# A change to a kernel

A Trainium2 kernel in raw Bass. Each change is traced through the code before it is run; then its result is given, and at the end why.

## The inputs

From the reference program:

~~~python
D_MODEL = 1024
BATCH = 1
SEQ = 1024
DEPTH = 1
DEC_BATCH = 1
DEC_SEQ = 32
PAST_LEN = 256
CHUNK = 64
Q_BLOCK = 128
EPS = 1e-6
DA_HEADS = 4
DA_DK = 64
DA_DV = 2 * DA_DK
DA_QK = DA_HEADS * 2 * DA_DK
DA_WIDTH = DA_HEADS * DA_DV
GLA_HEADS = 4
GLA_DK = 64
GLA_DV = 128
GLA_KW = GLA_HEADS * GLA_DK
GLA_VW = GLA_HEADS * GLA_DV
GLA_GATE_RANK = 16
GLA_TAU = 16.0
IN_SIZES = (DA_QK, DA_QK, DA_WIDTH, DA_WIDTH, GLA_KW, GLA_KW, GLA_VW, GLA_VW, GLA_GATE_RANK, 2 * D_MODEL)
D_IN = sum(IN_SIZES)
kernel_name = "hybrid_diffattn_gla_streaming_step"
_drawn_inputs = setup_inputs
def setup_inputs(seed: int = 0) -> dict:
    key = jax.random.key(seed)
    ks = jax.random.split(key, 20)
    f32 = jnp.float32
    nrm = lambda k, shape, s: (jax.random.normal(k, shape, f32) * s)
    return {
        "x_prompt": nrm(ks[0], (BATCH, SEQ, D_MODEL), 1.0),
        "x_sample": nrm(ks[1], (DEC_BATCH, DEC_SEQ, D_MODEL), 1.0),
        "cache_k": nrm(ks[2], (DEPTH, DEC_BATCH, PAST_LEN, DA_HEADS, 2, DA_DK), 1.0),
        "cache_v": nrm(ks[3], (DEPTH, DEC_BATCH, PAST_LEN, DA_HEADS, DA_DV), 1.0),
        "state_gla": nrm(ks[4], (DEPTH, DEC_BATCH, GLA_HEADS, GLA_DK, GLA_DV), 1.0),
        "norm_in_g": 1.0 + nrm(ks[5], (DEPTH, D_MODEL), 0.02),
        "w_in": nrm(ks[6], (DEPTH, D_MODEL, D_IN), D_MODEL ** -0.5),
        "w_alpha_up": nrm(ks[7], (DEPTH, GLA_GATE_RANK, GLA_KW), GLA_GATE_RANK ** -0.5),
        "b_alpha": nrm(ks[8], (DEPTH, GLA_KW), 0.1),
        "lambda_q1": nrm(ks[9], (DEPTH, DA_DK), 0.1),
        "lambda_k1": nrm(ks[10], (DEPTH, DA_DK), 0.1),
        "lambda_q2": nrm(ks[11], (DEPTH, DA_DK), 0.1),
        "lambda_k2": nrm(ks[12], (DEPTH, DA_DK), 0.1),
        "da_norm_g": 1.0 + nrm(ks[13], (DEPTH, DA_DV), 0.02),
        "gla_norm_g": 1.0 + nrm(ks[14], (DEPTH, GLA_DV), 0.02),
        "w_branch_a": nrm(ks[15], (DEPTH, DA_WIDTH, D_MODEL), DA_WIDTH ** -0.5),
        "w_branch_b": nrm(ks[16], (DEPTH, GLA_VW, D_MODEL), GLA_VW ** -0.5),
        "w_out": nrm(ks[17], (DEPTH, D_MODEL, D_MODEL), D_MODEL ** -0.5),
        "norm_final_g": 1.0 + nrm(ks[18], (D_MODEL,), 0.02),
    }
def setup_inputs(seed=0):
    import zlib
    import numpy as np
    out = dict(_drawn_inputs(seed))
    spreads = {}
    factors = {'lambda_q1': 31.112,
     'lambda_k1': 45.773,
     'lambda_k2': 31.752,
     'da_norm_g': 37.558,
     'gla_norm_g': 30.898,
     'norm_final_g': 8.416,
     'lambda_q2': 8.0}
    for name, (base, spread) in spreads.items():
        noise = np.random.default_rng([zlib.crc32(name.encode()), seed]).standard_normal(out[name].shape)
        drawn = base * np.exp(spread * noise) if base else spread * noise
        out[name] = __import__('jax').numpy.asarray(drawn.astype(out[name].dtype))
    for name, factor in factors.items():
        out[name] = (out[name] * factor).astype(out[name].dtype)
    return out
~~~

## The kernel

This version passes the check below. Parts that the changes do not touch are left out, as marked.

~~~python
from contextlib import ExitStack
import numpy as np
import concourse.bass as bass
from concourse import mybir
D = 1024
SEQ, DEC, PAST = 1024, 32, 256
T = SEQ + DEC
P = 128
KD_ = D // P
TT = SEQ // P
NTT = TT + 1
TH = T // 3
H = 4
DK, DV = 64, 128
GDK, GDV = 64, 128
# ... lines 16 to 19 left out
NLEV = 7
NCO = 3
NFI = NLEV - NCO
MIDL = 4
KC = T + PAST
# ... lines 25 to 27 left out
BIG = -1e30
# ... lines 29 to 32 left out
STEPS = H * NTT
COLS = {"ga": O_GA, "gk": O_GK, "gq": O_GQ, "gv": O_GV, "gg": O_GG, "mg": O_MG,
        "dq": O_DQ, "dk": O_DK, "dv": O_DV, "dg": O_DG}
X_ORDER = """sq0 ms0 xn0 sq1 ms1 sq2 ms2 xn1 xn2 gain hi0 hi1 lo0 xt0,0 xt0,1 xt0,2 xt0,3 lo1 sq3 ms3 unit0,0,0
 xt0,4 xt0,5 xt0,6 xt0,7 sq4 xn3 ms4 sq5 ms5 unit0,0,1 unit1,0,0 xn4 sq6 xn5 ms6 sq7 unit1,0,1
# ... lines 38 to 45 stand in the diff
OINF = 2.0 ** 48
def ntok(i):
    return P if i < TT else DEC
def levels(n):
    return [l for l in range(NLEV) if (64 >> l) < n]
# ... lines 51 to 73 left out
def unit_no(t, th):
    return 2 * th + t if t < 2 else 3 * t + th
def units_done(t):
    return unit_no(t, 2) + 1
def stage_list(tiles):
    at = {(k, i): t for t, (k, i, _) in enumerate(tiles)}
    stages = []
    later, branch, carried = [], [], []
    def whole(kind, i):
        for th in range(3):
# ... lines 84 to 87 left out
    def unit(kind, i, th):
# ... lines 89 to 97 left out
            stages.append(("split", t + 1))
        stages.append(("unit", t, th, 0))
# ... lines 100 to 105 stand in the diff
            elif kind in ("gv", "dv", "dk"):
                later.extend(("tokens", t, q) for q in range(3))
            elif kind == "dq" and i == 0:
                stages.append(("cload", 0))
            elif kind == "mg":
                stages.append(("mgout", t))
                if t == len(tiles) - 1:
                    stages.append(("gate", 1))
                elif t == len(tiles) - 2:
                    stages.append(("gate", 0))
        if t == len(tiles) - 1:
            branch.append(("bsplit", th))
    part = {name: [(k, i, th) for k, i in v for th in range(3)] for name, v in phases().items()}
    def shares(units, weights):
        out, done = [], 0
        for n in range(len(weights)):
            upto = round(len(units) * sum(weights[:n + 1]) / sum(weights))
            out.append(units[done:upto])
            done = upto
# ... lines 125 to 134 left out
    for j in range(2):
# ... lines 136 to 146 left out
        for c in range(NTT):
# ... lines 148 to 156 left out
            stages.append(("gS", j, c))
# ... lines 158 to 163 stand in the diff
    stages.append(("obout",))
    def step(s, units, more=()):
        def at_step(n):
            return divmod(n, NTT) if 0 <= n < STEPS else None
# ... lines 168 to 173 stand in the diff
            stages.append(("aV",) + two)
# ... lines 175 to 177 left out
        for n, u in enumerate(units):
# ... lines 179 to 182 left out
            if n == 0 and now and now[1] == 1:
# ... lines 184 to 189 stand in the diff
        if three:
            stages.append(("aO",) + three)
        if now:
            stages.append(("aC",) + now)
# ... lines 194 to 200 left out
    last = len(b_units) - sum(DRAIN)
    cost = [(u, 2) for u in part["att"]] + [(u, 1) for u in b_units[:last]]
    halves = [u for u, c in cost for _ in range(c)]
    fill, seen = [], set()
    for part_ in shares(halves, [100 - load(s) for s in range(STEPS)]):
        fill.append([u for u in dict.fromkeys(part_) if u not in seen])
        seen.update(part_)
    for s in range(STEPS):
        h, i = divmod(s, NTT)
        if s == NTT:
            stages.append(("obload",))
        if i == 4 and h + 1 < H:
            stages.append(("vload", h + 1))
        more = [("asplit", s - STEPS + 2)] if s >= STEPS - 2 else []
        step(s, fill[s], more)
# ... lines 216 to 233 left out
def hybrid_kernel(nc, a, o):
    F = mybir.dt.float32
    R = mybir.dt.float32r
    ALU = mybir.AluOpType
    ACT = mybir.ActivationFunctionType
    AX = mybir.AxisListType
# ... lines 240 to 246 stand in the diff
    ft_at = {(k, i): t for t, (k, i, _) in enumerate(tiles)}
    bank_of, nth = {}, {}
    users, last, held = [0, 0], 1, None
    for st in stages:
        if st[0] == "gN":
            held = None
        elif st[0] in ("tokens", "la", "gE", "gT", "gS", "gO", "cache", "aX", "aV", "aO"):
# ... lines 254 to 273 left out
    ob_dram = nc.dram_tensor("gla_branch_scratch", (P, H * T), F, kind="Internal").ap()
    ctx = ExitStack()
    with ctx:
        def sem(name):
            return ctx.enter_context(nc.semaphore(name))
        def keep(name, shape, dt=F):
            return ctx.enter_context(nc.sbuf_tensor(name, shape, dt))
# ... lines 281 to 290 left out
        FT = [keep(f"feature_stage{s}", [P, T]) for s in range(NFT)]
        inner = ExitStack()
        OAB = inner.enter_context(nc.sbuf_tensor("branch_out", [P, H, T], F))
        inner.close()
        BLA = keep("da_branch_lo", [P, H, T], R)
        stat = keep("stats", [P, 64])
        sm = keep("softmax_stats", [P, 4, 8])
        def region(build):
            inner = ExitStack()
            got = build(lambda name, shape, dt=F: inner.enter_context(nc.sbuf_tensor(name, shape, dt)))
            inner.close()
            return got
        def region_a(kind):
            inner = ExitStack()
            def al(name, shape, dt=R):
                return inner.enter_context(nc.sbuf_tensor(name, shape, dt))
            if kind == "x":
                got = (al("x_hi", [P, KD_, T]), al("x_lo", [P, KD_, T]))
            elif kind == "gla_branch":
                got = (al("mix_b", [P, KD_, T], F), al("gla_branch_hi", [P, H, T]), al("gla_branch_lo", [P, H, T]))
            else:
                got = (al("mixed_hi", [P, KD_, T]), al("w_out_hi1", [P, KD_, 512]), al("w_out_lo1", [P, KD_, 512]))
            return inner, got
        inner, (MB, BHB, BLB) = region_a("gla_branch")
# ... lines 315 to 319 left out
        rows, gin = region(lambda al: ([al(f"x_rows{s}", [P, D]) for s in range(NTT)],
                                       al("norm_in_rows", [P, D])))
# ... lines 322 to 359 stand in the diff
        MXS = BHA[:, :, :].rearrange("p h t -> p (h t)")[:, 0:KD_ * 2 * DEC].rearrange("p (k b t) -> p k b t", k=KD_, b=2)
        PJ = [ctx.enter_context(nc.psum_tensor(f"proj_bank{s}", [P, 512], F)) for s in range(2)]
        SC = ctx.enter_context(nc.psum_tensor("score_banks", [P, 4, 512], F))
        TB = [ctx.enter_context(nc.psum_tensor(f"turn_bank{b}", [P, 512], F)) for b in range(2)]
# ... lines 364 to 381 left out
        s_unit = sem("unit_done")
        s_uout = sem("unit_out")
        s_silu = sem("silu_done")
        s_mgst = [sem(f"merge_stored{s}") for s in range(NFT)]
# ... lines 386 to 402 left out
        s_gl = sem("level_scores_done")
# ... lines 404 to 410 left out
        s_obst = sem("gla_branch_stored")
# ... lines 412 to 414 left out
        s_sc = sem("scores_done")
        s_nb = sem("minus_max")
        s_ex = sem("probs_written")
# ... lines 418 to 421 left out
        s_ors = sem("da_rstd")
        s_ona = sem("da_normed")
        s_lam = sem("lambda_done")
        s_lame = sem("lambda_exp")
        s_obld = sem("gla_branch_loaded")
        s_bh = sem("gla_branch_hi")
        s_bl = sem("gla_branch_lo")
        s_ah = sem("da_branch_hi")
        s_al = sem("da_branch_lo")
# ... lines 431 to 436 left out
        s_mxh = sem("mixed_hi_written")
# ... lines 438 to 444 stand in the diff
        s_y2 = sem("residual_added")
# ... lines 446 to 455 left out
        def filled(eng, st):
            eng.wait_ge(s_full[bank_of[st]], nth[st])
        def freed(eng, st):
            eng.wait_ge(s_free[bank_of[st]], nth[st])
# ... lines 460 to 513 left out
        def tok(i):
            return slice(P * i, P * i + ntok(i))
# ... lines 516 to 526 left out
        def _(sp):
            def load_w(w):
# ... lines 529 to 531 left out
                if w < NP_:
                    c0 = tiles[w][2]
# ... lines 534 to 540 left out
                src = w_ba if kind == "a" else w_bb
                for e in range(2):
                    c0 = P * (2 * i + e)
# ... lines 544 to 568 left out
            for st in stages:
# ... lines 570 to 593 left out
                elif kind == "obout":
                    freed(sp, ("gT", 1, NTT - 1))
                    sp.wait_ge(s_sout, 128)
                    sp.dma_start(ob_dram, OAB[:, :, :].rearrange("p h t -> p (h t)")).then_inc(s_obst, 16)
                elif kind == "tokens" and st[2] == 2 and tiles[st[1]][0] != "gv":
                    tk, h, _ = tiles[st[1]]
# ... lines 600 to 605 left out
                        dp_, ds_ = dp[0, 0, :, h, :].rearrange("(i p) d -> p i d", p=P), ds[0, 0, :, h, :]
                    rows_ = t_["TM"] if tk == "dk" else t_["V"][h % 2]
                    sp.dma_start(dp_, rows_[:, 0:TT, :]).then_inc(s_tmst, 16)
# ... lines 609 to 615 stand in the diff
                        sp.wait_ge(s_tmst, 32 * 2 * H)
                        for s in range(NFT):
# ... lines 618 to 624 left out
                    sp.dma_start(gates[n % 3], tanh_dram[KD_ * (1 - n // KD_) + n % KD_, :, :]).then_inc(s_tld[n % 3], 16)
                elif kind == "cload":
# ... lines 627 to 635 stand in the diff
                        load_cache_v(0)
                elif kind == "vload":
                    h = st[1]
                    if h >= 2:
                        filled(sp, ("aV", h - 2, NTT - 1))
# ... lines 641 to 653 left out
            for s in range(3):
                sp.wait_ge(s_yst[s], 16 * (3 + (s == TT % 3)))
            sp.wait_ge(s_sout, 128)
# ... lines 657 to 662 stand in the diff
                if i:
                    act.wait_ge(s_xss, i)
                nc.scalar.activation(FT[0][0:n, 0:D], rows[i][0:n, :], ACT.Square,
                                     accum_out=stat[0:n, i:i + 1]).then_inc(s_xss, 1)
            for st in stages:
                kind = st[0]
                b = bank_of.get(st, 0)
                turn, full, free = TB[b], s_full[b], s_free[b]
                if kind == "sq":
                    square_x(st[1])
                elif kind == "xt":
                    q, k = st[1], st[2]
                    b = KD_ * q + k
                    cols = slice(P * XG[q][0], min(P * (XG[q][-1] + 1), T))
# ... lines 677 to 686 left out
                elif kind == "unit" and st[3] == 1:
                    t, th = st[1], st[2]
                    tk, i, _ = tiles[t]
                    u = unit_no(t, th)
                    cols = slice(TH * th, TH * (th + 1))
                    bank = PJ[u % 2][:, 0:TH]
                    if th == 0 and t in ft_no and ft_no[t] >= NFT:
                        old = ft_tiles[ft_no[t] - NFT]
                        ok = tiles[old][0]
                        if ok == "mg":
                            act.wait_ge(s_mgst[ft_no[old] % NFT], 16 * (mg_slot_no[old] + 1))
                        elif ok in ("gg", "dg"):
# ... lines 699 to 712 stand in the diff
                            act.wait_ge(s_gateset, 1)
                        nc.scalar.activation(g["GA"][0:2 * RANK, cols], bank[0:2 * RANK, :], ACT.Copy).then_inc(s_uout, 1)
                    elif tk == "gk":
                        nc.scalar.activation(g["GK"][:, cols], bank, ACT.Copy).then_inc(s_uout, 1)
                    elif tk == "gq":
# ... lines 718 to 725 stand in the diff
                        nc.scalar.activation(FT[ft_no[t] % NFT][:, cols], bank, ACT.Copy).then_inc(s_uout, 1)
                    elif tk == "mg":
                        nc.scalar.activation(FT[ft_no[t] % NFT][:, cols], bank, ACT.Tanh, scale=0.5).then_inc(s_uout, 1)
                    else:
                        nc.scalar.activation(FT[ft_no[t] % NFT][:, cols], bank, ACT.Copy).then_inc(s_uout, 1)
                elif kind == "la":
                    LW = LW9
                    act.wait_ge(s_gconst, 96)
                    nc.scalar.activation(g["GM"][:, :, :], GMF, ACT.Copy).then_inc(s_gm, 1)
# ... lines 735 to 737 left out
                    nc.scalar.activation(LW[:, 0:TT, :], z8, ACT.Abs).then_inc(s_ab, 1)
                    nc.scalar.activation(LW[0:DEC, TT, :], turn[0:DEC, 0:2 * P], ACT.Abs).then_inc(s_ab, 1)
# ... lines 740 to 744 left out
                elif kind == "la3":
# ... lines 746 to 750 left out
                    nc.scalar.activation(g["LAH"][:, :], g["LA"][:, 0, 0:P], ACT.Copy).then_inc(s_lahi, 1)
                elif kind == "tokens":
                    t, q = st[1], st[2]
                    tk, i, _ = tiles[t]
# ... lines 755 to 767 left out
                elif kind == "gE":
# ... lines 769 to 775 left out
                    nc.scalar.activation(g["BC"][:, 0:n], turn[:, 2 * P:2 * P + n], ACT.Copy).then_inc(s_gb, 1)
                    nc.scalar.activation(E[:, NLEV, 0:n], turn[:, 2 * P:2 * P + n], ACT.Exp).then_inc(s_gx, 1)
                    nc.scalar.activation(g["KDT"][k % 2][0:n, :], turn[0:n, 0:P], ACT.Exp).then_inc(s_kx, 1)
                    if k + 1 < 2 * NTT:
                        j2, c2 = divmod(k + 1, NTT)
                        n2 = ntok(c2)
                        nc.scalar.activation(g["LAH"][0:n2, :], g["LA"][0:n2, c2, P * j2:P * j2 + P],
                                             ACT.Copy).then_inc(s_lahi, 1)
# ... lines 784 to 788 left out
                elif kind == "gO":
                    n = ntok(st[2])
                    filled(act, st)
                    if st[1] or st[2]:
                        act.wait_ge(s_gss, 2 * (NTT * st[1] + st[2]))
                    for e in range(2):
                        nc.scalar.activation(g["KSQ"][0:n, e, :], turn[0:n, GDV * e:GDV * (e + 1)], ACT.Square,
                                             accum_out=stat[0:n, 42 + e:43 + e]).then_inc(s_gss, 1)
                elif kind == "bsplit":
# ... lines 798 to 804 stand in the diff
                    freed(act, ("aO", h, upto - 1))
                    nc.scalar.activation(BHA[:, h, t0:t1], OAB[:, h, t0:t1], ACT.Copy).then_inc(s_ah, 1)
                elif kind == "aunit":
# ... lines 808 to 810 left out
                    nc.scalar.activation(MXH[:, f, TH * th:TH * (th + 1)], mixw[v % 2][:, :], ACT.Copy).then_inc(s_mxh, 1)
# ... lines 812 to 818 stand in the diff
                    n, nk = ntok(i), cols_of(i)[1]
                    if s:
                        act.wait_ge(s_a, s)
                    else:
                        freed(act, ("gT", 1, NTT - 1))
                    if s >= 2:
                        h2, i2 = divmod(s - 2, NTT)
                        for q in range(len(groups(len(key_tiles(i2))))):
                            filled(act, ("aX", h2, i2, q))
                    for m in range(2):
                        act.wait_ge(s_nb, 2 * s + m + 1)
                        pm = t_["P0"][s % 2] if m == 0 else t_["P1"]
                        nc.scalar.activation(pm[0:n, 0:nk],
# ... lines 832 to 837 stand in the diff
                    n = ntok(i)
                    if s >= 2:
                        h2, i2 = divmod(s - 2, NTT)
                        filled(act, ("aV", h2, i2))
# ... lines 842 to 846 left out
                    last.then_inc(free, 1)
# ... lines 848 to 854 left out
            nc.scalar.activation(MXS[:, :, 0, :], MXH[:, :, SEQ:T].bitcast(F), ACT.Copy).then_inc(s_mxs, 1)
# ... lines 856 to 863 left out
        def _(pool):
# ... lines 865 to 904 left out
        def _(dve):
            chain = [0]
            def link(ins):
                chain[0] += 1
                ins.then_inc(s_dwork, 1)
                dve.wait_ge(s_dwork, chain[0])
# ... lines 911 to 921 left out
            def mixed_lo(v):
                f, th = divmod(v, 3)
                cols = slice(TH * th, TH * (th + 1))
# ... lines 925 to 930 stand in the diff
                turn, full, free = TB[b], s_full[b], s_free[b]
# ... lines 932 to 942 left out
                elif kind == "xt":
                    q, k = st[1], st[2]
                    b = KD_ * q + k
                    cols = slice(P * XG[q][0], min(P * (XG[q][-1] + 1), T))
                    dve.wait_ge(s_xh, b + 1)
                    nc.vector.scalar_tensor_tensor(out=XL[:, k, cols], in0=SC[:, b % 4, 0:cols.stop - cols.start],
                                                   scalar=gain[:, k:k + 1], in1=XH[:, k, cols].bitcast(F),
                                                   op0=ALU.mult, op1=ALU.subtract).then_inc(s_xl, 1)
# ... lines 951 to 964 left out
                elif kind == "silu":
                    t = st[1]
                    tk, i, _ = tiles[t]
# ... lines 968 to 1003 left out
                    nc.vector.tensor_tensor(g["KDT"][k % 2][0:n, :], g["KDT"][k % 2][0:n, :], turn[0:n, P:2 * P],
                                            ALU.mult).then_inc(free, 1)
# ... lines 1006 to 1021 left out
                elif kind == "gL":
# ... lines 1023 to 1026 left out
                    ML, AT = g["ML"], g["AT"]
# ... lines 1028 to 1074 left out
                elif kind == "gT":
                    j, c = st[1], st[2]
                    n = ntok(c)
                    filled(dve, st)
                    nc.vector.scalar_tensor_tensor(out=OAB[:, 2 * j:2 * j + 2, tok(c)], in0=psum3(turn, 2, n),
                                                   scalar=norm_g[:, 3:4], in1=g["GG"][:, :, tok(c)],
                                                   op0=ALU.mult, op1=ALU.mult).then_inc(free, 1)
# ... lines 1082 to 1088 stand in the diff
                    dve.wait_ge(s_ah, st[1] + 1)
                    nc.vector.tensor_tensor(BLA[:, h, t0:t1], OAB[:, h, t0:t1], BHA[:, h, t0:t1].bitcast(F),
                                            ALU.subtract).then_inc(s_al, 1)
                elif kind == "bunit":
                    f, th = st[1], st[2]
                    u = 3 * f + th
                    cols = slice(TH * th, TH * (th + 1))
# ... lines 1096 to 1099 left out
                elif kind == "aunit":
                    f, th = st[1], st[2]
                    v = 3 * f + th
                    cols = slice(TH * th, TH * (th + 1))
                    dve.wait_ge(s_aunit, v + 1)
                    if v == 0:
                        dve.wait_ge(s_tmst, 32 * 2 * H)
# ... lines 1107 to 1109 left out
                    nc.vector.scalar_tensor_tensor(out=mixw[v % 2][:, :], in0=gates[(KD_ + f) % 3][:, cols], scalar=1.0,
                                                   in1=SC[:, v % 4, 0:TH], op0=ALU.add, op1=ALU.mult).then_inc(s_mixa, 1)
                    dve.wait_ge(s_mixa, v + 1)
                    dve.wait_ge(s_bout, u_last)
                    nc.vector.tensor_tensor(mixw[v % 2][:, :], mixw[v % 2][:, :], MB[:, f, cols], ALU.add).then_inc(s_mix, 1)
                    if v:
                        mixed_lo(v - 1)
                elif kind == "aN":
# ... lines 1118 to 1123 left out
                    nc.vector.tensor_scalar(t_["ONA"][0:n, :], t_["OS"][0:n, :], stat[0:n, 61:62],
                                            stat[0:n, 60:61], ALU.mult, ALU.mult).then_inc(s_ona, 1)
                elif kind == "aS":
                    h, i = st[1], st[2]
                    s, n, nk = NTT * h + i, ntok(i), cols_of(i)[1]
# ... lines 1129 to 1139 stand in the diff
                    mm = sm[0:n, s % 4, :]
                    dve.wait_ge(s_ex, 2 * (s + 1))
                    link(nc.vector.reciprocal(mm[:, 6:8], mm[:, 4:6]))
                    link(nc.vector.tensor_scalar(mm[:, 7:8], mm[:, 7:8], mm[:, 4:5], lam[0:n, 5:6],
# ... lines 1144 to 1147 left out
                elif kind == "aV":
# ... lines 1149 to 1154 left out
                    nc.vector.tensor_scalar(t_["OS"][0:n, :], turn[0:n, 0:DV], sm[0:n, s % 4, 6:7], None,
                                            ALU.mult).then_inc(free, 1)
# ... lines 1157 to 1207 left out
        def _(pe):
# ... lines 1209 to 1212 left out
            for st in stages:
                kind = st[0]
                b = bank_of.get(st, 0)
                turn, full, free = TB[b], s_full[b], s_free[b]
# ... lines 1217 to 1234 left out
                elif kind == "unit":
                    t, th = st[1], st[2]
                    u = unit_no(t, th)
                    cols = slice(TH * th, TH * (th + 1))
                    bank = PJ[u % 2][:, 0:TH]
# ... lines 1240 to 1256 left out
                elif kind == "bunit":
                    f, th = st[1], st[2]
                    u = 3 * f + th
                    cols = slice(TH * th, TH * (th + 1))
# ... lines 1261 to 1271 left out
                elif kind == "aunit":
                    f, th = st[1], st[2]
                    v = 3 * f + th
                    cols = slice(TH * th, TH * (th + 1))
                    w = NP_ + LATE.index(("a", f // 2))
                    pe.wait_ge(s_wlo, w + 1)
                    if v < 4:
                        pe.wait_ge(s_ex, 2 * H * NTT)
                    else:
                        pe.wait_ge(s_mixa, v - 3)
                    for k in range(H):
                        if v < 3:
                            pe.wait_ge(s_al, k + 1 + (th if k == H - 1 else 0))
# ... lines 1285 to 1287 left out
                elif kind in ("rank", "la"):
# ... lines 1289 to 1291 left out
                    elif st[1] == 0:
                        pe.wait_ge(s_uout, units_done(t))
                        pe.wait_ge(s_gconst, 96)
                    for i in XG[st[1] if kind == "rank" else 2]:
                        out = SC[:, i // 2, 2 * P * (i % 2):2 * P * (i % 2 + 1)] if i < TT else turn[0:DEC, 0:2 * P]
                        last = nc.tensor.matmul(out, g["GA"][:, tok(i)], g["WU"][:, :], start=True, stop=True)
                    if kind == "la":
                        last.then_inc(full, 1)
# ... lines 1300 to 1306 stand in the diff
                    last.then_inc(full, 1)
                elif kind == "gE":
# ... lines 1309 to 1318 left out
                    pe.wait_ge(s_uout, units_done(ft_at["gk", j]))
                    nc.tensor.transpose(turn[0:n, P:2 * P], g["GK"][:, tok(c)], ident[:, :]).then_inc(full, 1)
                elif kind == "gL":
# ... lines 1322 to 1328 left out
                    keys = [(k0, min(k0 + 64, n)) for k0 in range(0, n, 64)]
# ... lines 1330 to 1375 left out
                    nc.tensor.matmul(turn[:, 0:2 * GDV], g["KDT"][k % 2][0:n, :], g["GV"][0:n, c, :],
                                     start=True, stop=True).then_inc(full, 1)
# ... lines 1378 to 1385 left out
                elif kind == "cache":
# ... lines 1387 to 1389 left out
                    for e in range(2):
                        last = nc.tensor.transpose(turn[:, P * e:P * (e + 1)], t_["CK"][:, e, :], ident[:, :])
                    last.then_inc(full, 1)
                elif kind == "aS":
                    h, i = st[1], st[2]
# ... lines 1395 to 1423 stand in the diff
                    kt = key_tiles(i)
# ... lines 1425 to 1427 left out
                    for e in gr:
                        c0, w, _ = kt[e]
# ... lines 1430 to 1453 left out
            for i in range(NTT):
                n = ntok(i)
                for e in range(2):
# ... lines 1457 to 1465 left out
                    for k in range(KD_):
                        pe.wait_ge(s_mxl, 3 * k + 1 + min((P * i + n - 1) // TH, 2))
# ... lines 1468 to 1481 left out
def constants():
    s, t = np.arange(P)[:, None], np.arange(P)[None, :]
    sums = np.stack([s <= t, s > t], axis=1).astype(np.float32)
    masks = np.zeros((P, NFI, 64), np.float32)
    coarse = np.eye(P, dtype=np.float32)
    for l in range(NLEV):
        half = 64 >> l
        if l < NCO:
            coarse[(s // (2 * half) == t // (2 * half)) & (s % (2 * half) < half) & (t % (2 * half) >= half)] = 1.0
# ... lines 1491 to 1501 stand in the diff
    nc = _bacc.Bacc("TRN2", target_bir_lowering=False, num_devices=1)
    arrays, aps = {}, {}
    for name, arr in [(n, np.ascontiguousarray(inputs[n])) for n in _INS] + list(constants().items()):
        arrays[f"in_{name}"] = arr
        aps[name] = nc.dram_tensor(f"in_{name}", arr.shape, mybir.dt.from_np(arr.dtype), kind="ExternalInput").ap()
# ... lines 1507 to 1510 left out
~~~

## The check

Each version is built for the chip and then run in the instruction-level simulator with its race detector on. The run must end, and the outputs must be finite and agree with the reference within bounds. A version can fail by a data race, a semaphore race, a deadlock, NaN or inf, wrong values, a read of memory that it has not written, or a refusal by the build. The simulator fills memory that was never written with NaN and refuses most reads of bytes that still belong to an earlier tile. The race detector takes semaphore waits and drains, with what follows from them, as order. Queue order serves between TensorE's matmuls and transposes, except in the row-tile case below; on another engine it does not order a compute instruction's write after an earlier compute instruction's read, whatever the distance. It also counts as data races, when nothing orders them, two engines on one PSUM bank and 32-partition quadrant, reads included; two matmuls from different row tiles of one tiling mode into one bank and quadrant; and two Pool instructions in which different Q7 cores both read or both write the same 16 partitions, the cores being counted from each operand's start partition. A wait on an engine's compute instruction covers its earlier compute instructions. Most reads of SBUF or PSUM bytes last written under another tensor's name are refused, padding included.

## Change 1, to the kernel above

~~~diff
--- before.py
+++ after.py
@@ -38,8 +38,8 @@
  xt1,0 xt1,1 xt1,2 xt1,3 xn6 ms7 sq8 ms8 unit0,1,0 xt1,4 xt1,5 xt1,6 xt1,7 xn7 xn8 unit0,1,1 unit1,1,0
  xt2,0 xt2,1 xt2,2 xt2,3 unit1,1,1 xt2,4 xt2,5 xt2,6 xt2,7 unit0,2,0 unit0,2,1 lam split2 unit1,2,0 rank0 unit1,2,1 rank1"""
 XG = [range(3 * g, 3 * g + 3) for g in range(3)]
-G_KEPT = 2 * 2 * 8 * P + NTT * 2 * GDV + 2 * T + 2 * P + 2 * NLEV * 64 + 3 * 2 * P + 2 * T + NTT * 2 * P + 2 * P + (NLEV + 2) * P + NLEV * 64 + 4 * GDV
-REST = G_KEPT - (3 * T + KC + (NTT + 2) * DV + 3 * SEQ + 2 * TT * P + 3 * DV)
+G_KEPT = 2 * 2 * 8 * P + NTT * 2 * GDV + 2 * T + 2 * P + 2 * NFI * 64 + 2 * 3 * P + 2 * T + NTT * 2 * P + 2 * P + 2 * P + NFI * 64 + 2 * P + 4 * GDV
+REST = G_KEPT - (2 * 4 * P + 3 * T + 2 * KC + (NTT + 2) * DV + 3 * SEQ + 2 * TT * P + 3 * DV)
 OSC = 2.0 ** -40
 OCLAMP = 2.0 ** 60
 LAM_BOUND = 2.0 ** 110
@@ -100,6 +100,8 @@
         if later:
             stages.append(later.pop(0))
         stages.append(("unit", t, th, 1))
+        if kind == "dk":
+            stages.append(("ks", i, th))
         if th == 2:
             if kind in ("gg", "dg"):
                 stages.append(("silu", t))
@@ -158,6 +160,8 @@
             stages.append(("gO", j, c))
     for n, u in enumerate(part["third"]):
         unit(*u)
+        if n == 0:
+            stages.append(("qd", 0, 0))
         if n < 2:
             stages.append(("gN" if n == 0 else "gT", 1, NTT - 1))
     flush()
@@ -168,6 +172,8 @@
         now, one, two, three = (at_step(s - n) for n in range(4))
         if now:
             stages.append(("aS",) + now)
+        if at_step(s + 1):
+            stages.append(("qd",) + at_step(s + 1))
         if three:
             stages.append(("aN",) + three)
         if two:
@@ -184,6 +190,8 @@
                 stages.append(("cache", now[0]))
                 if now[0] + 1 < H:
                     stages.append(("cload", now[0] + 1))
+        if now and now[1] == 1:
+            stages.append(("kc", now[0]))
         stages.extend(more)
         if one and len(groups(len(key_tiles(one[1])))) == 2:
             stages.append(("aX",) + one + (1,))
@@ -240,7 +248,7 @@
     tiles = projection_tiles()
     stages = stage_list(tiles)
     NP_ = len(tiles)
-    ft_tiles = [t for t, (k, _, _) in enumerate(tiles) if k not in ("ga", "gk", "gq", "dq", "dk")]
+    ft_tiles = [t for t, (k, _, _) in enumerate(tiles) if k not in ("ga", "gk", "gq", "dq")]
     ft_no = {t: n for n, t in enumerate(ft_tiles)}
     silu_no = {t: n for n, t in enumerate([t for t in ft_tiles if tiles[t][0] in ("gg", "dg")])}
     NFT = 2
@@ -322,38 +330,39 @@
         g = region(lambda al: dict(
             E=[al(f"decays{s}", [P, 8, P]) for s in range(2)], QE=[al(f"q_decayed{s}", [P, 8, P]) for s in range(2)],
             GV=al("gla_v", [P, NTT, 2 * GDV]), GG=al("gla_gate", [P, 2, T]),
-            KDT=[al(f"k_to_end{s}", [P, P]) for s in range(2)], ML=al("level_scores", [P, 2, NFI, 64]), REST0=al("recurrent_pad0", [P, 2 * NCO * 64]),
+            KDT=[al(f"k_to_end{s}", [P, P]) for s in range(2)], ML=al("level_scores", [P, 2, NFI, 64]),
             KSQ=al("square_junk", [P, 2, GDV]), AT=al("gla_scores", [P, 2, P]), ON=al("gla_out", [P, 2, GDV]),
             GK=al("gla_k", [P, T]), GQ=al("gla_q", [P, T]), LA=al("log_alpha", [P, NTT, 2 * P]),
             LAH=al("log_alpha_hi", [P, P], R), LAL=al("log_alpha_lo", [P, P], R),
             GM=al("running_sums", [P, 2, P], R), MK=al("level_masks", [P, NFI, 64]), CM=al("coarse_mask", [P, P]),
-            BC=al("log_decay", [P, P]), REST=al("recurrent_pad", [P, NCO * 64 + (NLEV - 2) * P]),
+            BC=al("log_decay", [P, P]),
             S=al("state", [P, 2, GDV]), SS=al("state_sample", [P, 2, GDV]),
             GA=al("gate_rank", [2 * RANK + 1, T]), WU=al("w_alpha", [2 * RANK + 1, 2 * P]),
             LW=al("log_alpha_work", [P, NTT * 2 * P])))
         def attention(al):
             low = dict(
-                GATE=[al(f"da_gate{s}", [P, T]) for s in range(2)], Q1=al("da_q1", [P, T]), K1=al("da_k1", [P, KC]),
+                QD=[al(f"q_stacked{s}", [P, 4, P], R) for s in range(2)],
+                GATE=[al(f"da_gate{s}", [P, T]) for s in range(2)], Q1=al("da_q1", [P, T]), K1=al("k_stacked1", [P, 2, KC], R),
                 V1=al("da_v1", [P, NTT + 2, DV]),
                 P0=[al(f"probs0_{s}", [P, SEQ]) for s in range(2)], P1=al("probs1", [P, SEQ]),
                 AT=[al(f"probsT{s}", [P, TT, P]) for s in range(2)],
                 OS=al("da_out", [P, DV]), OC=al("da_out_scaled", [P, DV]), ONA=al("da_out_normed", [P, DV]))
-            al("recurrent_rest", [P, REST - H * T])
-            low["OBS"] = al("gla_branch_stage", [P, H, T])
+            al("recurrent_rest", [P, REST])
             high = dict(
-                Q0=al("da_q0", [P, T]), K0=al("da_k0", [P, KC]), V0=al("da_v0", [P, NTT + 2, DV]),
-                CK=al("cache_k_stage", [P, 2, P]), MR=al("chunk_mask", [P, P + 64]), TM=al("tokens_stage", [P, NTT, P]))
+                Q0=al("da_q0", [P, T]), K0=al("k_stacked0", [P, 2, KC], R), V0=al("da_v0", [P, NTT + 2, DV]),
+                CK=al("cache_k_stage", [P, 2, P]), TM=al("tokens_stage", [P, NTT, P]))
             both = {**low, **high}
             return {**both, **{x: [both[x + "0"], both[x + "1"]] for x in "QKV"}}
         t_ = region(attention)
+        OBS = BLA[:, :, :].bitcast(F)
         GMF = g["LW"][:, 0:2 * P].rearrange("p (l t) -> p l t", l=2)
         LW9 = g["LW"][:, :].rearrange("p (i f) -> p i f", i=NTT)
         def final_products(al):
             got = al("mixed_lo", [P, KD_, T], R), al("w_out_hi0", [P, KD_, 512], R)
             mix0 = al("mix_work0", [P, TH])
-            al("da_branch_pad", [P, G_KEPT - H * T - KD_ * T - KD_ * 512 - TH])
-            got += (al("da_branch_hi", [P, H, T], R), al("w_out_lo0", [P, KD_, 512], R))
-            al("gate_place", [P, 2 * P + P + 64 + NTT * P + T + KC + (NTT + 2) * DV - KD_ * 512])
+            w_lo0 = al("w_out_lo0", [P, KD_, 512], R)
+            got += (al("da_branch_hi", [P, H, T], R), w_lo0)
+            al("gate_place", [P, G_KEPT + 2 * P + NTT * P + T + 2 * KC + (NTT + 2) * DV - KD_ * T - 2 * KD_ * 512 - TH - H * T])
             return got + ([mix0, al("mix_work1", [P, TH])],)
         MXL, WOH0, BHA, WOL0, mixw = region(final_products)
         WOH, WOL = (WOH0, WOH1), (WOL0, WOL1)
@@ -438,7 +447,13 @@
         s_mxl = sem("mixed_lo_written")
         s_mxs = sem("sample_stationary_set")
         s_gconst = sem("gla_consts_loaded")
-        s_mrld = sem("chunk_mask_loaded")
+        s_ksh = sem("k_stacked_hi")
+        s_ks = sem("k_stacked")
+        s_kch = sem("cache_k_stacked_hi")
+        s_kc = sem("cache_k_stacked")
+        s_qdz = sem("q_stacked_zeros")
+        s_qdh = sem("q_stacked_hi")
+        s_qd = sem("q_stacked")
         s_gfin = sem("final_gain_loaded")
         s_xres = [sem(f"residual_loaded{s}") for s in range(3)]
         s_y = sem("out_product_done")
@@ -609,7 +624,7 @@
                     sp.dma_start(ds_, rows_[0:DEC, TT, :]).then_inc(s_tmst, 16)
                 elif kind == "obload":
                     sp.wait_ge(s_obst, 16)
-                    sp.dma_start(t_["OBS"][:, :, :].rearrange("p h t -> p (h t)"), ob_dram).then_inc(s_obld, 16)
+                    sp.dma_start(OBS.rearrange("p h t -> p (h t)"), ob_dram).then_inc(s_obld, 16)
                 elif kind == "gate":
                     n = st[1]
                     if n == 0:
@@ -627,9 +642,8 @@
                     h = st[1]
                     if h == 0:
                         sp.wait_ge(s_laset, 1)
-                        sp.dma_start(t_["MR"][:, :], a["c_chunk_mask"]).then_inc(s_mrld, 16)
                     else:
-                        filled(sp, ("cache", h - 1))
+                        sp.wait_ge(s_kc, h)
                     sp.dma_start(t_["CK"][:, :, :], a["cache_k"][0, 0, :, h, :, :]
                                  .rearrange("(i p) m d -> p i (m d)", p=P)).then_inc(s_ckld, 16)
                     if h == 0:
@@ -657,6 +671,11 @@
             sp.wait_ge(s_tmst, 32 * 2 * H)
         @block.scalar
         def _(act):
+            def keys_hi(h, cols, src, s_hi):
+                for m in range(2):
+                    r = slice(64 * m, 64 * m + 64)
+                    last = nc.scalar.activation(t_["K"][h % 2][r, m, cols], src[r, :], ACT.Copy)
+                last.then_inc(s_hi, 1)
             def square_x(i):
                 act.wait_ge(s_xload[i], 16)
                 n = ntok(i)
@@ -699,14 +718,16 @@
                             act.wait_ge(s_silu, silu_no[old] + 1)
                         else:
                             filled(act, ("tokens", old, 2))
+                            if ok == "dk":
+                                act.wait_ge(s_ks, 3 * (tiles[old][1] + 1))
                     if th == 0 and tk in ("gk", "gq") and i:
                         act.wait_ge(s_gl, NTT)
                     if th == 0 and tk == "gg" and i >= 2:
                         freed(act, ("gT", 0, NTT - 1))
                     if th == 0 and tk == "dg" and i >= 2:
                         freed(act, ("aO", i - 2, NTT - 1))
-                    if th == 0 and tk in ("dq", "dk") and i >= 2:
-                        act.wait_ge(s_sc, 2 * NTT * (i - 1))
+                    if th == 0 and tk == "dq" and i >= 2:
+                        act.wait_ge(s_qd, NTT * (i - 1))
                     act.wait_ge(s_unit, u + 1)
                     if tk == "ga":
                         if th == 0:
@@ -718,8 +739,6 @@
                         nc.scalar.activation(g["GQ"][:, cols], bank, ACT.Copy, scale=GDK ** -0.5).then_inc(s_uout, 1)
                     elif tk == "dq":
                         nc.scalar.activation(t_["Q"][i % 2][:, cols], bank, ACT.Copy).then_inc(s_uout, 1)
-                    elif tk == "dk":
-                        nc.scalar.activation(t_["K"][i % 2][:, cols], bank, ACT.Copy).then_inc(s_uout, 1)
                     elif tk in ("gg", "dg"):
                         dst = g["GG"][:, i % 2, cols] if tk == "gg" else t_["GATE"][i % 2][:, cols]
                         nc.scalar.activation(dst, bank, ACT.Tanh, scale=0.5)
@@ -798,7 +817,7 @@
                     cols = slice(TH * st[1], TH * (st[1] + 1))
                     act.wait_ge(s_unit, unit_no(NP_ - 1, st[1]) + 1)
                     act.wait_ge(s_obld, 16)
-                    nc.scalar.activation(BHB[:, :, cols], t_["OBS"][:, :, cols], ACT.Copy).then_inc(s_bh, 1)
+                    nc.scalar.activation(BHB[:, :, cols], OBS[:, :, cols], ACT.Copy).then_inc(s_bh, 1)
                 elif kind == "asplit":
                     h, t0, t1, upto = pieces[st[1]]
                     act.wait_ge(s_bl, 3)
@@ -812,7 +831,7 @@
                 elif kind == "cache":
                     h = st[1]
                     filled(act, st)
-                    nc.scalar.activation(t_["K"][h % 2][:, T:KC], turn[:, 0:PAST], ACT.Copy).then_inc(free, 1)
+                    nc.scalar.activation(t_["CK"][:, :, :].rearrange("p i f -> p (i f)"), turn[:, 0:PAST], ACT.Copy).then_inc(free, 1)
                 elif kind == "aS":
                     h, i = st[1], st[2]
                     s = NTT * h + i
@@ -832,6 +851,31 @@
                                              SC[0:n, 2 * m:2 * m + 2, :].rearrange("p b c -> p (b c)")[:, 0:nk],
                                              ACT.Exp, bias=sm[0:n, s % 4, 2 + m:3 + m], scale=SCALE,
                                              accum_out=sm[0:n, s % 4, 4 + m:5 + m]).then_inc(s_ex, 1)
+                elif kind == "qd":
+                    h, i = st[1], st[2]
+                    s, n = NTT * h + i, ntok(i)
+                    if s == 0:
+                        act.wait_ge(s_gl, 2 * NTT - 1)
+                    if s >= 2:
+                        act.wait_ge(s_sc, 2 * (s - 1))
+                    if i == 0:
+                        act.wait_ge(s_uout, units_done(ft_at["dq", h]))
+                    for m in range(2):
+                        for e in (m, 1 - m):
+                            last = nc.scalar.activation(t_["QD"][s % 2][64 * e:64 * e + 64, 2 * m, 0:n],
+                                                        t_["Q"][h % 2][64 * m:64 * m + 64, tok(i)], ACT.Copy)
+                    last.then_inc(s_qdh, 1)
+                elif kind == "ks":
+                    h, th = st[1], st[2]
+                    t, cols = ft_at["dk", h], slice(TH * th, TH * (th + 1))
+                    if h >= 2 and th == 0:
+                        act.wait_ge(s_sc, 2 * NTT * (h - 1))
+                    act.wait_ge(s_uout, unit_no(t, th) + 1)
+                    keys_hi(h, cols, FT[ft_no[t] % NFT][:, cols], s_ksh)
+                elif kind == "kc":
+                    h = st[1]
+                    freed(act, ("cache", h))
+                    keys_hi(h, slice(T, KC), t_["CK"][:, :, :].rearrange("p i f -> p (i f)"), s_kch)
                 elif kind == "aX":
                     h, i, q = st[1], st[2], st[3]
                     s = NTT * h + i
@@ -925,6 +969,12 @@
                 dve.wait_ge(s_mxh, v + 1)
                 nc.vector.tensor_tensor(MXL[:, f, cols], mixw[v % 2][:, :], MXH[:, f, cols].bitcast(F),
                                         ALU.subtract).then_inc(s_mxl, 1)
+            def keys_lo(h, cols, src, s_done):
+                for m in range(2):
+                    r, other = slice(64 * m, 64 * m + 64), slice(64 - 64 * m, P - 64 * m)
+                    K = t_["K"][h % 2]
+                    last = nc.vector.tensor_tensor(K[other, m, cols], src[r, :], K[r, m, cols].bitcast(F), ALU.subtract)
+                last.then_inc(s_done, 1)
             for st in stages:
                 kind = st[0]
                 b = bank_of.get(st, 0)
@@ -1082,7 +1132,7 @@
                 elif kind == "bsplit":
                     cols = slice(TH * st[1], TH * (st[1] + 1))
                     dve.wait_ge(s_bh, st[1] + 1)
-                    nc.vector.tensor_tensor(BLB[:, :, cols], t_["OBS"][:, :, cols], BHB[:, :, cols].bitcast(F),
+                    nc.vector.tensor_tensor(BLB[:, :, cols], OBS[:, :, cols], BHB[:, :, cols].bitcast(F),
                                             ALU.subtract).then_inc(s_bl, 1)
                 elif kind == "asplit":
                     h, t0, t1, _ = pieces[st[1]]
@@ -1129,11 +1179,39 @@
                     mm = sm[0:n, s % 4, :]
                     for m in range(2):
                         dve.wait_ge(s_sc, 2 * s + m + 1)
+                        if i < TT:
+                            w = nk - 64
+                            link(nc.vector.memset(SC[0:64, 2 * m + w // 512, w % 512:w % 512 + 64], BIG))
                         link(nc.vector.reduce_max(mm[:, m:m + 1],
                                                   SC[0:n, 2 * m:2 * m + 2, :].rearrange("p b c -> p (b c)")[:, 0:nk],
                                                   axis=AX.X))
                         nc.vector.tensor_scalar(mm[:, 2 + m:3 + m], mm[:, m:m + 1], -SCALE, None,
                                                 ALU.mult).then_inc(s_nb, 1)
+                elif kind == "ks":
+                    h, th = st[1], st[2]
+                    cols = slice(TH * th, TH * (th + 1))
+                    dve.wait_ge(s_ksh, 3 * h + th + 1)
+                    keys_lo(h, cols, FT[ft_no[ft_at["dk", h]] % NFT][:, cols], s_ks)
+                elif kind == "qd":
+                    h, i = st[1], st[2]
+                    s, n = NTT * h + i, ntok(i)
+                    QD, Q = t_["QD"][s % 2], t_["Q"][h % 2]
+                    if s == 0:
+                        dve.wait_ge(s_gl, 2 * NTT - 1)
+                        for x in t_["QD"]:
+                            nc.vector.memset(x[64:P, 1, :].bitcast(F), 0.0)
+                            last = nc.vector.memset(x[0:64, 3, :].bitcast(F), 0.0)
+                        last.then_inc(s_qdz, 1)
+                    dve.wait_ge(s_qdh, s + 1)
+                    for m in range(2):
+                        r = slice(64 * m, 64 * m + 64)
+                        last = nc.vector.tensor_tensor(QD[r, 2 * m + 1, 0:n], Q[r, tok(i)], QD[r, 2 * m, 0:n].bitcast(F),
+                                                       ALU.subtract)
+                    last.then_inc(s_qd, 1)
+                elif kind == "kc":
+                    h = st[1]
+                    dve.wait_ge(s_kch, h + 1)
+                    keys_lo(h, slice(T, KC), t_["CK"][:, :, :].rearrange("p i f -> p (i f)"), s_kc)
                 elif kind == "aC":
                     h, i = st[1], st[2]
                     s, n, nk = NTT * h + i, ntok(i), cols_of(i)[1]
@@ -1300,7 +1378,7 @@
                 elif kind == "tokens":
                     t = st[1]
                     pe.wait_ge(s_uout, units_done(t))
-                    x = t_["K"][tiles[t][1] % 2] if tiles[t][0] == "dk" else FT[ft_no[t] % NFT]
+                    x = FT[ft_no[t] % NFT]
                     take()
                     for e, i in enumerate(groups(NTT)[st[2]]):
                         last = nc.tensor.transpose(turn[0:ntok(i), P * e:P * (e + 1)], x[:, tok(i)], ident[:, :])
@@ -1395,29 +1473,23 @@
                     s, n = NTT * h + i, ntok(i)
                     c0, nk = cols_of(i)
                     if i == 0:
-                        pe.wait_ge(s_uout, units_done(ft_at["dk", h]))
+                        pe.wait_ge(s_ks, 3 * (h + 1))
                     if i == TT:
-                        freed(pe, ("cache", h))
+                        pe.wait_ge(s_kc, h + 1)
                     if not s:
-                        pe.wait_ge(s_mrld, 16)
-                    nb = -(-nk // 512)
-                    for b in range(nb):
-                        w = min(512, nk - 512 * b)
-                        cc = slice(c0 + 512 * b, c0 + 512 * b + w)
-                        masked = i < TT and b == nb - 1
-                        done = [None, None]
-                        for m in range(2):
-                            r = slice(64 * m, 64 * m + 64)
-                            if s and b == 0:
-                                pe.wait_ge(s_ex, 2 * s - 1 + m)
-                            done[m] = nc.tensor.matmul(SC[0:n, 2 * m + b, 0:w], t_["Q"][h % 2][r, tok(i)],
-                                                       t_["K"][h % 2][r, cc], start=True, stop=not masked)
-                        for m in range(2) if masked else ():
-                            r = slice(64 * m, 64 * m + 64)
-                            done[m] = nc.tensor.matmul(SC[0:n, 2 * m + b, w - 64:w], t_["MR"][r, 0:P],
-                                                       t_["MR"][r, P:P + 64], start=False, stop=True)
+                        pe.wait_ge(s_qdz, 1)
+                    pe.wait_ge(s_qd, s + 1)
+                    QD, K = t_["QD"][s % 2], t_["K"][h % 2]
                     for m in range(2):
-                        done[m].then_inc(s_sc, 1)
+                        if s:
+                            pe.wait_ge(s_ex, 2 * s - 1 + m)
+                        for b in range(-(-nk // 512)):
+                            w = min(512, nk - 512 * b)
+                            keys = K[:, m, c0 + 512 * b:c0 + 512 * b + w]
+                            out = SC[0:n, 2 * m + b, 0:w]
+                            nc.tensor.matmul(out, QD[:, 2 * m, 0:n], keys, start=True, stop=False)
+                            last = nc.tensor.matmul(out, QD[:, 2 * m + 1, 0:n], keys, start=False, stop=True)
+                        last.then_inc(s_sc, 1)
                 elif kind == "aX":
                     h, i, q = st[1], st[2], st[3]
                     s, n = NTT * h + i, ntok(i)
@@ -1491,11 +1563,7 @@
         else:
             c = np.arange(64)[None, :]
             masks[:, l - NCO, :] = (s // (2 * half) == c // half) & (s % (2 * half) < half)
-    chunk = np.zeros((P, P + 64), np.float32)
-    for r in (0, 64):
-        chunk[r, 0:64] = 1.0
-        chunk[r, P:] = BIG
-    return {"c_ident": np.eye(P, dtype=np.float32), "c_levels": sums, "c_level_masks": masks, "c_coarse_mask": coarse, "c_chunk_mask": chunk}
+    return {"c_ident": np.eye(P, dtype=np.float32), "c_levels": sums, "c_level_masks": masks, "c_coarse_mask": coarse}
 def kernel(**inputs):
     import concourse.bacc as _bacc
     from concourse.bass_utils import run_bass_kernel_spmd as _run
~~~

### Trace

1. The diff, in order:
- `G_KEPT`, `REST`: new sums, in floats per partition.
- stages: adds `ks` (after each dk unit), `qd` (one step ahead) and `kc` (step i = 1).
- `ft_tiles`: dk now has an FT slot.
- `g`: drops both pads and their bytes.
- `attention`: adds `QD` [P,4,P]x2, doubles `K0`/`K1` to [P,2,KC] in R, drops `MR` and `OBS`.
- `OBS` becomes `BLA[:, :, :].bitcast(F)`.
- `final_products`: `WOL0` and `BHA` move.
- Semaphores: seven added, `s_mrld` removed.
- SP: obload target, cload wait.
- ACT: `keys_hi`, dq wait, `cache` into `CK`, `qd`, `ks`, `kc`.
- DVE: `keys_lo`, mask memset in SC, `qd`, `ks`, `kc`.
- PE: tokens read FT; scores become two float32r matmuls per bank; mask matmul removed.
- Constants: the chunk mask is gone.

2. Sizes. T = 1056, KC = 1312, NFI = 4. `G_KEPT` = 4096 + 2304 + 2112 + 256 + 512 + 768 + 2112 + 2304 + 256 + 256 + 256 + 256 + 512 = 16000. The tensors of `g` from E to SS sum to the same. `REST` = 16000 - (1024 + 3168 + 2624 + 1408 + 3072 + 2048 + 384) = 2272, positive. High part: 1056 + 2624 + 1408 + 256 + 1152 = 6496, so attention ends at 22496. Before it was 17216 + 5376 = 22592. Space shrinks. `gate_place` = 22496 - 21216 = 1280, positive. No build refusal from space.

3. Is the score algebra right? `keys_hi` puts hi(k_m) on rows r of `K[:, m]`; `keys_lo` puts the remainder on the other 64 rows. `QD[:, 2m]` has hi(q_m) on both halves, and `QD[:, 2m+1]` has the q remainder on rows r. Its other half is zeroed: `x[64:P, 1, :]` for m = 0, `x[0:64, 3, :]` for m = 1. The sum is qh·kh + qh·kl + ql·kh, short only of the small product. The `start=True` matmul opens each bank and the second accumulates with `start=False`; m = 0 uses banks 0 and 1, m = 1 banks 2 and 3. Good.

4. Is QD reused safely? At s = 2 ACT waits `s_sc >= 2`, so the PE has finished step 0 on slot 0. At s = 20 it waits 38, step 18. At s = 35 it waits 68, step 33. DVE writes the remainder after `s_qdh >= s + 1`, which carries ACT's wait. The PE waits `s_qd >= s + 1`, and `s_qdz` at s = 0. QD covers exactly the 1024 floats of E[0]; `qd(0,0)` comes after the last `gO` on ACT, whose `filled` depends on work of k = 17, and it also waits `s_gl >= 17`. The zeroing waits on `s_gl` too. Some consumers of E are left out.

5. Mask. At i = 0, w = 64 and the memset hits bank 2m, columns 64 to 127, rows 0 to 63. At i = 3, w = 448: columns 448 to 511 of bank 2m. At i = 7, w = 960: bank 2m+1, columns 448 to 511. The write is fp32, which the Trainium skill's page "PSUM — Partial Sum Buffer" allows VectorE. It follows `s_sc >= 2s+m+1`, and `link` waits before `reduce_max`. While DVE touches m = 0 the PE is in banks 2 and 3. For the next step the PE waits on `s_ex`, which follows `s_nb`. Closed.

6. CK: `cache` overwrites CK after the transposes that read it; `filled` orders that. `kc` waits `freed(act, ("cache", h))`, and SP reloads after `s_kc >= h`, counted once per head. `ks` raises `s_ks` to 3(h+1), and the PE waits for that. The FT slot waits for `tokens` and for `s_ks`. These close.

7. OBS is now BLA. Which bytes are those? The allocation reads
`OAB = inner.enter_context(nc.sbuf_tensor("branch_out", [P, H, T], F))`
`inner.close()`
`BLA = keep("da_branch_lo", [P, H, T], R)`.
OAB is released before BLA is allocated, with the same shape and a 4-byte dtype, the same close-and-reuse device that `region` uses. BLA starts where OAB started: 4224 floats, fully aliased. The asplit line fits that, subtracting in place element by element: `BLA[:, h, t0:t1], OAB[:, h, t0:t1], BHA...`.

8. What is alive in OAB when OBS is filled? First the GLA branch: `gT` writes it, and `obout` stores it to DRAM after `freed(sp, ("gT", 1, NTT - 1))`. The reload exists because OAB is then used again. The asplit code on ACT waits `freed(act, ("aO", h, upto - 1))` and copies `OAB[:, h, t0:t1]` into `BHA`, the attention branch. So `aO` deposits head h, tile i into OAB. The body of `aO` is left out, but asplit has no other source.

9. Times. `aO` lags `aS` by three steps: aO(0,0) is in step 3, aO(0,5) in step 8, aO(0,6) in step 9, aO(0,8) in step 11, aO(3,8) past step 35. `obload` is appended when `s == NTT`, s = 9. SP does `sp.wait_ge(s_obst, 16)` and then `sp.dma_start(OBS.rearrange(...), ob_dram)`, which writes all four heads of the aliased bytes. It waits for no aO. The printed wait on `s_obld` is ACT's `act.wait_ge(s_obld, 16)` in bsplit, which is appended only with the last projection tile. At aO(0,6) to aO(0,8) no printed line makes DVE wait for this DMA.

10. Could something else order the pair? SP's `filled`/`freed` waits in earlier stages may put some early aO before the DMA, but the aO writes just after step 9 have no edge from the DMA's completion. `s_obst` orders the store before the reload, not the reload itself. Before the change OBS had its own bytes, `gla_branch_stage`, so no edge was needed. A DMA write and DVE writes to the same SBUF bytes are thus unordered: a data race.

11. Would order alone save it? No. The load at step 9 replaces the finished tiles of head 0, and later aO writes replace parts of the GLA branch before bsplit reads them. Bsplit would read bytes last written under the name `branch_out`, and asplit bytes of head 0 last written under `da_branch_lo`. Those are refusals or wrong values, but bsplit comes long after step 9.

12. Other moves. BHA now lies at 16992 to 21216, over Q0's tail, K0, V0 and half of CK. Its first write is at step 34, when head 3 uses set 1. DMA stores out of V0 are covered if a bunit has already waited for the gates, as SP waits `s_tmst` at gate 0. WOL0 now lies at 12896 to 16992, over part of AT, the OS group and most of Q0; its writer is left out. The memset of QD through `.bitcast(F)` feeds a float32r matmul; the Trainium skill does not say whether the build objects. None of these is a firm fault.

13. Weighing: sizes, score algebra, mask and new semaphores hold. The certain fault is `OBS` on BLA's bytes, which are OAB's, with the step-9 DMA unordered against the aO writes around it. It is met before the mislabelled reads of bsplit and asplit. The forecast is a data race between the obload DMA and the attention branch's writes.

Verdict before the run: it fails with a data race (chance of passing: 6 in 100).

### Result

The version failed with a data race.

~~~text
RaceCondition: Single-core race (core 0)
WRITE(branch_out) without proper synchronization with prior op WRITE(da_branch_lo) that updates gla_branch_loaded to 16, but this WRITE only waited on gla_branch_loaded >= 0. The prior op is SDMA packets on HWDGE queue of SP (qSPDynamicHW) engines 0,1,2,3,4,5,6,7,8,9,10,11,12,13,14,15 (#92 on engine 0).
Prior Instruction I-199 :  SP DMACopy wait:S[gla_branch_stored]>=16 out=[dt.float32@da_branch_lo_set:[[4224, 128], [1, 4224]]] in=[dt.float32@gla_branch_scratch_set:[[4224, 128], [1, 4224]]] queue=qSPDynamicHW mode=Copy oob_is_err=True cce_op=AluOpType.bypass single_packet=False ant_dge_precooked=True  update:S[gla_branch_loaded]+=16
Current Instruction I-3643 : DVE TensorScalarPtr wait:S[turn_bank0_full]>=60 out=[dt.float32@branch_out_set+512:[[4224, 128], [1, 128]]] in=[dt.float32@turn_bank0_set:[[512, 128], [1, 128]], dt.float32@branch_norm_gains_set+2:[[4, 128], [1, 1]], dt.float32@da_gate0_set+512:[[1056, 128], [1, 128]]] op0=AluOpType.mult reverse0=False op1=AluOpType.mult reverse1=False apply_transpose=False is_tensor_scalar_addr=False is_scalar_tensor_tensor=True is_tensor_tensor_scan=False negate_second_output=False  update:S[turn_bank0_free]++1
~~~

## Trying a fix

Steps 7 to 10 found it: I-199 is the obload DMA under `da_branch_lo`, I-3643 the `branch_out` write of aO(0,4), offset 512, waiting on no `gla_branch_loaded`. OBS needs bytes free until bsplit; BLB supplies them once the last projection unit has read each third.

~~~diff
--- before.py
+++ after.py
@@ -216,6 +216,4 @@
     for s in range(STEPS):
         h, i = divmod(s, NTT)
-        if s == NTT:
-            stages.append(("obload",))
         if i == 4 and h + 1 < H:
             stages.append(("vload", h + 1))
@@ -355,5 +353,5 @@
             return {**both, **{x: [both[x + "0"], both[x + "1"]] for x in "QKV"}}
         t_ = region(attention)
-        OBS = BLA[:, :, :].bitcast(F)
+        OBS = BLB[:, :, :].bitcast(F)
         GMF = g["LW"][:, 0:2 * P].rearrange("p (l t) -> p l t", l=2)
         LW9 = g["LW"][:, :].rearrange("p (i f) -> p i f", i=NTT)
@@ -623,7 +621,12 @@
                     sp.dma_start(dp_, rows_[:, 0:TT, :]).then_inc(s_tmst, 16)
                     sp.dma_start(ds_, rows_[0:DEC, TT, :]).then_inc(s_tmst, 16)
-                elif kind == "obload":
+                elif kind == "bsplit":
+                    th = st[1]
+                    cols = slice(TH * th, TH * (th + 1))
                     sp.wait_ge(s_obst, 16)
-                    sp.dma_start(OBS.rearrange("p h t -> p (h t)"), ob_dram).then_inc(s_obld, 16)
+                    sp.wait_ge(s_unit, unit_no(NP_ - 1, th) + 1)
+                    if th:
+                        sp.wait_ge(s_obld, 16 * th)
+                    sp.dma_start(OBS[:, :, cols], ob_dram.rearrange("p (h t) -> p h t", h=H)[:, :, cols]).then_inc(s_obld, 16)
                 elif kind == "gate":
                     n = st[1]
@@ -817,5 +820,5 @@
                     cols = slice(TH * st[1], TH * (st[1] + 1))
                     act.wait_ge(s_unit, unit_no(NP_ - 1, st[1]) + 1)
-                    act.wait_ge(s_obld, 16)
+                    act.wait_ge(s_obld, 16 * (st[1] + 1))
                     nc.scalar.activation(BHB[:, :, cols], OBS[:, :, cols], ACT.Copy).then_inc(s_bh, 1)
                 elif kind == "asplit":
~~~

Each third lands in BLB after `s_unit` shows its x_lo columns read. ACT copies it and DVE subtracts in place after `s_bh`, so no `branch_out` byte is touched. Space is unchanged, and each DMA waits for the previous count of `s_obld`. The wait follows only earlier stages, so no deadlock is expected. The main risk is a hidden fault around the moved WOL0 or BHA, whose writers or neighbours are partly left out. Chance of passing: 66 in 100.

The patched version passed the check.

The pass confirms that moving OBS to BLB and timing each reload by `s_unit` closes the fault; WOL0 and BHA brought no error either, and the patched version was not run on a chip. It is a cure: the reload no longer writes the bytes of `branch_out`. It gives up the early reload, and `s_obld` keeps the three loads from overlapping. "The wait follows only earlier stages" rested partly on left-out placement of bsplit.

## Why change 1 failed

The rule is the message's: two writes to the same bytes, first from a DMA on SP and then from an engine, need a wait between them; program position on SP gives DVE no order. The aliasing is in the code. Before the change the reload had its own bytes, `gla_branch_stage`, apart from `branch_out`. A wait alone would not have been enough, since the GLA branch and the attention output would both be live in one buffer. A chip would be harmed too (not run): the DMA can overwrite attention tiles, or those tiles the reloaded branch.

The trace in hindsight. The forecast was right. Steps 7 to 10 decided it: the alias, the later use of OAB, and a DMA ordered only by `s_obst`. Step 9 named aO(0,6) to aO(0,8); the reported pair is aO(0,4), earlier in stage order, which step 10's doubt about early tiles left open and the message settles as unordered. Step 11's "replaces the finished tiles of head 0" was too firm, since the DMA came before tile 4's write in the reported run. Its mislabelled reads were not reached, and the patched version lacks them, since bsplit reads BLB. Step 8 inferred aO's destination from the asplit lines; the message confirms it. The WOL0 writer and some of E's consumers were also unseen; the patched version leaves both placements alone and passes.

To carry over. When a staging buffer is moved onto another tensor's bytes, list every tensor that shares them and check that no other tenant is live from the load's issue to the last read of what it loaded; a DMA's stage position does not order it against another engine's writes.
